# Moving the loads of the turned Toeplitz table (`t_away` to `t2`) from the scalar engine's queue to the sync engine's queue

A Trainium2 kernel in raw Bass, reviewed for correctness before it was run.

## The reference

~~~python
import math
import jax, jax.numpy as jnp
from jax import lax
import numpy as np
D_MODEL = 1024
BATCH = 1
SEQ = 512
DEPTH = 1
DEC_BATCH = 1
DEC_SEQ = 64
PAST_LEN = 512
CHUNK = 64
SSM_WIDTH = D_MODEL
SSM_GROUP = 16
SSM_GROUPS = SSM_WIDTH // SSM_GROUP
SSM_STATE = 64
N_HEADS = 16
HEAD_DIM = 64
N_KV_HEADS = 4
Q_PER_KV = N_HEADS // N_KV_HEADS
ATT_WIDTH = N_HEADS * HEAD_DIM
KV_WIDTH = N_KV_HEADS * HEAD_DIM
WINDOW = 128
WIN_CHUNKS = WINDOW // CHUNK
N_MEM = 256
X_HEADS = 4
X_HEAD_DIM = D_MODEL // X_HEADS
X_WIDTH = X_HEADS * X_HEAD_DIM
D_FF = 4 * D_MODEL
EPS = 1e-6
NEG_INF = -1e30
OFF_Q = SSM_WIDTH
OFF_K = OFF_Q + ATT_WIDTH
OFF_V = OFF_K + KV_WIDTH
OFF_GS = OFF_V + KV_WIDTH
OFF_GA = OFF_GS + D_MODEL
IN_WIDTH = OFF_GA + D_MODEL
kernel_name = "hybrid_s5_swa_streaming_step"
def rmsnorm(x, g):
    x32 = x.astype(jnp.float32)
    y = x32 * lax.rsqrt(jnp.mean(x32 * x32, axis=-1, keepdims=True) + EPS) * g.astype(jnp.float32)
    return y.astype(x.dtype)
def cmul(ar, ai, br, bi):
    return ar * br - ai * bi, ar * bi + ai * br
def alibi_slopes():
    h = jnp.arange(1, N_HEADS + 1, dtype=jnp.float32)
    return jnp.exp2(-8.0 * h / N_HEADS)
def ssm_discretize(a_re, a_im, log_dt, b_re, b_im):
    dt = jnp.exp(log_dt.astype(jnp.float32))[:, None]
    ar = a_re.astype(jnp.float32)
    ai = a_im.astype(jnp.float32)
    mag = jnp.exp(dt * ar)
    abar_re = mag * jnp.cos(dt * ai)
    abar_im = mag * jnp.sin(dt * ai)
    den = ar * ar + ai * ai
    nr = abar_re - 1.0
    ni = abar_im
    f_re = (nr * ar + ni * ai) / den
    f_im = (ni * ar - nr * ai) / den
    br = b_re.astype(jnp.float32)
    bi = b_im.astype(jnp.float32)
    bbar_re, bbar_im = cmul(f_re[..., None], f_im[..., None], br, bi)
    return abar_re, abar_im, bbar_re, bbar_im
def scan_combine(e1, e2):
    a1r, a1i, b1r, b1i = e1
    a2r, a2i, b2r, b2i = e2
    ar, ai = cmul(a2r, a2i, a1r, a1i)
    br, bi = cmul(a2r, a2i, b1r, b1i)
    return ar, ai, br + b2r, bi + b2i
def ssm_block(u, h_re, h_im, disc, c_re, c_im):
    abar_re, abar_im, bbar_re, bbar_im = disc
    bsz, length = u.shape[0], u.shape[1]
    ug = u.reshape(bsz, length, SSM_GROUPS, SSM_GROUP)
    bu_re = jnp.einsum('blgk,gpk->blgp', ug, bbar_re)
    bu_im = jnp.einsum('blgk,gpk->blgp', ug, bbar_im)
    ah_re, ah_im = cmul(abar_re, abar_im, h_re, h_im)
    bu_re = bu_re.at[:, 0].add(ah_re)
    bu_im = bu_im.at[:, 0].add(ah_im)
    a_re = jnp.broadcast_to(abar_re, bu_re.shape)
    a_im = jnp.broadcast_to(abar_im, bu_im.shape)
    _, _, s_re, s_im = lax.associative_scan(scan_combine, (a_re, a_im, bu_re, bu_im), axis=1)
    y = (jnp.einsum('blgp,gkp->blgk', s_re, c_re.astype(jnp.float32))
         - jnp.einsum('blgp,gkp->blgk', s_im, c_im.astype(jnp.float32)))
    return y.reshape(bsz, length, SSM_WIDTH), s_re[:, -1], s_im[:, -1]
def ssm_prompt(u, disc, c_re, c_im):
    bsz, length = u.shape[0], u.shape[1]
    n_chunks = length // CHUNK
    ub = u.reshape(bsz, n_chunks, CHUNK, SSM_WIDTH).transpose(1, 0, 2, 3)
    h0 = jnp.zeros((bsz, SSM_GROUPS, SSM_STATE), jnp.float32)
    def step(carry, u_blk):
        y_blk, hr, hi = ssm_block(u_blk, carry[0], carry[1], disc, c_re, c_im)
        return (hr, hi), y_blk
    (h_re, h_im), y = lax.scan(step, (h0, h0), ub)
    return y.transpose(1, 0, 2, 3).reshape(bsz, length, SSM_WIDTH), h_re, h_im
def band_attention(q, k, v, key_valid, sinks):
    nq, ns = q.shape[2], k.shape[2]
    scores = jnp.einsum('bnqkrd,bnskd->bnkrqs', q, k).astype(jnp.float32) * (HEAD_DIM ** -0.5)
    dist = jnp.abs(WINDOW + jnp.arange(nq)[:, None] - jnp.arange(ns)[None, :]).astype(jnp.float32)
    slopes = alibi_slopes().reshape(N_KV_HEADS, Q_PER_KV)[:, :, None, None]
    scores = scores - slopes * dist
    scores = jnp.where(key_valid[None, :, None, None, None, :], scores, NEG_INF)
    sink = sinks.astype(jnp.float32).reshape(N_KV_HEADS, Q_PER_KV)[:, :, None, None]
    m = jnp.maximum(jnp.max(scores, axis=-1, keepdims=True), sink)
    p = jnp.exp(scores - m)
    denom = jnp.sum(p, axis=-1, keepdims=True) + jnp.exp(sink - m)
    probs = (p / denom).astype(v.dtype)
    return jnp.einsum('bnkrqs,bnskd->bnqkrd', probs, v)
def swa_prompt(q, k, v, sinks):
    bsz, length = q.shape[0], q.shape[1]
    n_chunks = length // CHUNK
    qb = q.reshape(bsz, n_chunks, CHUNK, N_KV_HEADS, Q_PER_KV, HEAD_DIM)
    def band(t):
        tp = jnp.pad(t, ((0, 0), (WINDOW, 0), (0, 0), (0, 0)))
        blocks = tp.reshape(bsz, n_chunks + WIN_CHUNKS, CHUNK, N_KV_HEADS, HEAD_DIM)
        return jnp.concatenate([blocks[:, w:w + n_chunks] for w in range(WIN_CHUNKS + 1)], axis=2)
    key_pos = jnp.arange(n_chunks)[:, None] * CHUNK - WINDOW + jnp.arange(WINDOW + CHUNK)[None, :]
    out = band_attention(qb, band(k), band(v), key_pos >= 0, sinks)
    return out.reshape(bsz, length, ATT_WIDTH), k[:, -WINDOW:], v[:, -WINDOW:]
def swa_sample(q, k, v, cache_k, cache_v, sinks):
    bsz, nq = q.shape[0], q.shape[1]
    kk = jnp.concatenate([cache_k, k], axis=1)
    vv = jnp.concatenate([cache_v, v], axis=1)
    qb = q.reshape(bsz, 1, nq, N_KV_HEADS, Q_PER_KV, HEAD_DIM)
    valid = jnp.ones((1, WINDOW + nq), dtype=bool)
    out = band_attention(qb, kk[:, None], vv[:, None], valid, sinks)
    return out.reshape(bsz, nq, ATT_WIDTH), kk[:, -WINDOW:], vv[:, -WINDOW:]
def cross_attention(h, mk, mv, w_xq, w_xo):
    bsz, length = h.shape[0], h.shape[1]
    q = (h @ w_xq).reshape(bsz, length, X_HEADS, X_HEAD_DIM)
    s = jnp.einsum('blhd,bmhd->bhlm', q, mk).astype(jnp.float32) * (X_HEAD_DIM ** -0.5)
    p = jax.nn.softmax(s, axis=-1).astype(mv.dtype)
    o = jnp.einsum('bhlm,bmhd->blhd', p, mv).reshape(bsz, length, X_WIDTH)
    return o @ w_xo
def layer_forward(x, lp, mem_kv, ssm_h, win_kv):
    bsz, length = x.shape[0], x.shape[1]
    h = rmsnorm(x, lp['norm_mix_pre'])
    z = h @ lp['w_in']
    u, q, k, v, g_s, g_a = jnp.split(z, [OFF_Q, OFF_K, OFF_V, OFF_GS, OFF_GA], axis=-1)
    q = q.reshape(bsz, length, N_HEADS, HEAD_DIM)
    k = k.reshape(bsz, length, N_KV_HEADS, HEAD_DIM)
    v = v.reshape(bsz, length, N_KV_HEADS, HEAD_DIM)
    disc = ssm_discretize(lp['ssm_a_re'], lp['ssm_a_im'], lp['ssm_log_dt'], lp['ssm_b_re'], lp['ssm_b_im'])
    u32 = u.astype(jnp.float32)
    if ssm_h is None:
        y_ssm, h_re, h_im = ssm_prompt(u32, disc, lp['ssm_c_re'], lp['ssm_c_im'])
        att, win_k, win_v = swa_prompt(q, k, v, lp['attn_sinks'])
    else:
        y_ssm, h_re, h_im = ssm_block(u32, ssm_h[0], ssm_h[1], disc, lp['ssm_c_re'], lp['ssm_c_im'])
        att, win_k, win_v = swa_sample(q, k, v, win_kv[0], win_kv[1], lp['attn_sinks'])
    y_ssm = jax.nn.gelu(y_ssm + lp['ssm_d'].astype(jnp.float32) * u32)
    y_ssm = (y_ssm * jax.nn.sigmoid(y_ssm @ lp['w_glu'])).astype(x.dtype)
    mixed = jax.nn.sigmoid(g_s) * (y_ssm @ lp['p_ssm']) + jax.nn.sigmoid(g_a) * (att @ lp['p_att'])
    x = x + rmsnorm(mixed @ lp['w_out'], lp['norm_mix_post'])
    h = rmsnorm(x, lp['norm_x_pre'])
    x = x + rmsnorm(cross_attention(h, mem_kv[0], mem_kv[1], lp['w_xq'], lp['w_xo']), lp['norm_x_post'])
    h = rmsnorm(x, lp['norm_ff_pre'])
    x = x + rmsnorm(jnp.square(jax.nn.relu(h @ lp['w_ff1'])) @ lp['w_ff2'], lp['norm_ff_post'])
    return x, (win_k, win_v, h_re, h_im)
def setup_inputs(seed: int = 0) -> dict:
    key = jax.random.key(seed)
    ks = iter(jax.random.split(key, 48))
    f32 = jnp.float32
    def nrm(shape, scale):
        return jax.random.normal(next(ks), shape, f32) * scale
    def gain():
        return 1.0 + nrm((DEPTH, D_MODEL), 0.05)
    a_im = jnp.pi * jnp.arange(SSM_STATE, dtype=f32)
    return {
        'x_prompt': nrm((BATCH, SEQ, D_MODEL), 1.0),
        'x_sample': nrm((DEC_BATCH, DEC_SEQ, D_MODEL), 1.0),
        'mem_prompt': nrm((BATCH, N_MEM, D_MODEL), 1.0),
        'cache_win_k': nrm((DEPTH, DEC_BATCH, WINDOW, N_KV_HEADS, HEAD_DIM), 1.0),
        'cache_win_v': nrm((DEPTH, DEC_BATCH, WINDOW, N_KV_HEADS, HEAD_DIM), 1.0),
        'state_ssm_re': nrm((DEPTH, DEC_BATCH, SSM_GROUPS, SSM_STATE), 0.3),
        'state_ssm_im': nrm((DEPTH, DEC_BATCH, SSM_GROUPS, SSM_STATE), 0.3),
        'cache_mem_k': nrm((DEPTH, DEC_BATCH, N_MEM, X_HEADS, X_HEAD_DIM), 1.0),
        'cache_mem_v': nrm((DEPTH, DEC_BATCH, N_MEM, X_HEADS, X_HEAD_DIM), 1.0),
        'norm_mix_pre': gain(),
        'norm_mix_post': gain(),
        'w_in': nrm((DEPTH, D_MODEL, IN_WIDTH), D_MODEL ** -0.5),
        'ssm_a_re': -0.5 + nrm((DEPTH, SSM_GROUPS, SSM_STATE), 0.01),
        'ssm_a_im': a_im + nrm((DEPTH, SSM_GROUPS, SSM_STATE), 0.01),
        'ssm_log_dt': jax.random.uniform(next(ks), (DEPTH, SSM_GROUPS), f32, math.log(1e-3), math.log(1e-1)),
        'ssm_b_re': nrm((DEPTH, SSM_GROUPS, SSM_STATE, SSM_GROUP), (2 * SSM_GROUP) ** -0.5),
        'ssm_b_im': nrm((DEPTH, SSM_GROUPS, SSM_STATE, SSM_GROUP), (2 * SSM_GROUP) ** -0.5),
        'ssm_c_re': nrm((DEPTH, SSM_GROUPS, SSM_GROUP, SSM_STATE), SSM_STATE ** -0.5),
        'ssm_c_im': nrm((DEPTH, SSM_GROUPS, SSM_GROUP, SSM_STATE), SSM_STATE ** -0.5),
        'ssm_d': nrm((DEPTH, SSM_WIDTH), 1.0),
        'w_glu': nrm((DEPTH, SSM_WIDTH, SSM_WIDTH), SSM_WIDTH ** -0.5),
        'attn_sinks': nrm((DEPTH, N_HEADS), 0.5),
        'p_ssm': nrm((DEPTH, SSM_WIDTH, D_MODEL), SSM_WIDTH ** -0.5),
        'p_att': nrm((DEPTH, ATT_WIDTH, D_MODEL), ATT_WIDTH ** -0.5),
        'w_out': nrm((DEPTH, D_MODEL, D_MODEL), D_MODEL ** -0.5),
        'norm_x_pre': gain(),
        'norm_x_post': gain(),
        'norm_mem': gain(),
        'w_xq': nrm((DEPTH, D_MODEL, X_WIDTH), D_MODEL ** -0.5),
        'w_xk': nrm((DEPTH, D_MODEL, X_WIDTH), D_MODEL ** -0.5),
        'w_xv': nrm((DEPTH, D_MODEL, X_WIDTH), D_MODEL ** -0.5),
        'w_xo': nrm((DEPTH, X_WIDTH, D_MODEL), X_WIDTH ** -0.5),
        'norm_ff_pre': gain(),
        'norm_ff_post': gain(),
        'w_ff1': nrm((DEPTH, D_MODEL, D_FF), D_MODEL ** -0.5),
        'w_ff2': nrm((DEPTH, D_FF, D_MODEL), D_FF ** -0.5),
    }
def reference(x_prompt, x_sample, mem_prompt, cache_win_k, cache_win_v, state_ssm_re, state_ssm_im,
              cache_mem_k, cache_mem_v, norm_mix_pre, norm_mix_post, w_in, ssm_a_re, ssm_a_im, ssm_log_dt,
              ssm_b_re, ssm_b_im, ssm_c_re, ssm_c_im, ssm_d, w_glu, attn_sinks, p_ssm, p_att, w_out,
              norm_x_pre, norm_x_post, norm_mem, w_xq, w_xk, w_xv, w_xo, norm_ff_pre, norm_ff_post,
              w_ff1, w_ff2):
    params = dict(norm_mix_pre=norm_mix_pre, norm_mix_post=norm_mix_post, w_in=w_in,
                  ssm_a_re=ssm_a_re, ssm_a_im=ssm_a_im, ssm_log_dt=ssm_log_dt, ssm_b_re=ssm_b_re,
                  ssm_b_im=ssm_b_im, ssm_c_re=ssm_c_re, ssm_c_im=ssm_c_im, ssm_d=ssm_d, w_glu=w_glu,
                  attn_sinks=attn_sinks, p_ssm=p_ssm, p_att=p_att, w_out=w_out,
                  norm_x_pre=norm_x_pre, norm_x_post=norm_x_post, norm_mem=norm_mem,
                  w_xq=w_xq, w_xk=w_xk, w_xv=w_xv, w_xo=w_xo,
                  norm_ff_pre=norm_ff_pre, norm_ff_post=norm_ff_post, w_ff1=w_ff1, w_ff2=w_ff2)
    bp = mem_prompt.shape[0]
    xp, xs = x_prompt, x_sample
    wkp, wvp, srp, sip, mkp, mvp = [], [], [], [], [], []
    wks, wvs, srs, sis = [], [], [], []
    for l in range(DEPTH):
        lp = {name: arr[l] for name, arr in params.items()}
        mm = rmsnorm(mem_prompt, lp['norm_mem'])
        mk = (mm @ lp['w_xk']).reshape(bp, N_MEM, X_HEADS, X_HEAD_DIM)
        mv = (mm @ lp['w_xv']).reshape(bp, N_MEM, X_HEADS, X_HEAD_DIM)
        xp, (k_p, v_p, hr_p, hi_p) = layer_forward(xp, lp, (mk, mv), None, None)
        ssm_h = (state_ssm_re[l].astype(jnp.float32), state_ssm_im[l].astype(jnp.float32))
        xs, (k_s, v_s, hr_s, hi_s) = layer_forward(xs, lp, (cache_mem_k[l], cache_mem_v[l]), ssm_h,
                                                  (cache_win_k[l], cache_win_v[l]))
        wkp.append(k_p); wvp.append(v_p); srp.append(hr_p); sip.append(hi_p)
        mkp.append(mk); mvp.append(mv)
        wks.append(k_s); wvs.append(v_s); srs.append(hr_s); sis.append(hi_s)
    y_prompt, y_sample = xp, xs
    win_k_prompt = jnp.stack(wkp)
    win_v_prompt = jnp.stack(wvp)
    ssm_re_prompt = jnp.stack(srp)
    ssm_im_prompt = jnp.stack(sip)
    mem_k_prompt = jnp.stack(mkp)
    mem_v_prompt = jnp.stack(mvp)
    win_k_sample = jnp.stack(wks)
    win_v_sample = jnp.stack(wvs)
    ssm_re_sample = jnp.stack(srs)
    ssm_im_sample = jnp.stack(sis)
    return (y_prompt, y_sample, win_k_prompt, win_v_prompt, ssm_re_prompt, ssm_im_prompt,
            mem_k_prompt, mem_v_prompt, win_k_sample, win_v_sample, ssm_re_sample, ssm_im_sample)
_drawn_inputs = setup_inputs
def setup_inputs(seed=0):
    import zlib
    import numpy as np
    out = dict(_drawn_inputs(seed))
    spreads = {}
    factors = {'ssm_a_re': 54.385, 'attn_sinks': 6.217}
    for name, (base, spread) in spreads.items():
        noise = np.random.default_rng([zlib.crc32(name.encode()), seed]).standard_normal(out[name].shape)
        drawn = base * np.exp(spread * noise) if base else spread * noise
        out[name] = __import__('jax').numpy.asarray(drawn.astype(out[name].dtype))
    for name, factor in factors.items():
        out[name] = (out[name] * factor).astype(out[name].dtype)
    return out
~~~

## The kernel before

This version passed the check below.

Parts that the change does not touch are left out, as marked.

~~~python
import math
from contextlib import ExitStack
import concourse.bass as bass
from concourse import mybir
F32 = mybir.dt.float32
F32R = mybir.dt.float32r
I32 = mybir.dt.int32
ACT = mybir.ActivationFunctionType
ALU = mybir.AluOpType
AX = mybir.AxisListType
P = 128
D = 1024
KT = D // P
TP, TS = 512, 64
TT = TP + TS
HT = TT // 2
EPS = 1e-6
NMEM = 256
CH = 64
NKV, HD = 4, 64
KV = NKV * HD
PAIRS = 32
SB = 4
NB = TT // SB
NBP = TP // SB
PB = 4
MAGIC = 1.5 * 2.0 ** 23
TWO_PI = 2 * math.pi
# ... lines 29 to 31 left out
T_Z, T_PATT, T_GLU, T_PSSM, T_WOUT = 0, 36, 44, 52, 60
T_XK, T_XV, T_XQ, T_XO, T_FF = 68, 76, 84, 92, 100
QUARTERS = 4
T_END = T_FF + 16 * QUARTERS
AHEAD = 3
SSM_SLABS = {m: list(range(12 + 3 * m, 15 + 3 * m)) for m in range(8)}
G_MIX_PRE, G_MIX_POST, G_X_PRE, G_X_POST, G_MEM, G_FF_PRE, G_FF_POST, G_D = range(8)
VEC_ROWS = ("norm_mix_pre", "norm_mix_post", "norm_x_pre", "norm_x_post", "norm_mem", "norm_ff_pre", "norm_ff_post",
# ... lines 40 to 54 left out
def build(nc, a):
    ds = bass.ds
    ctx = ExitStack()
    with ctx:
        def at(off, name, shape, dt=F32):
            with ExitStack() as s:
                if off:
                    s.enter_context(nc.sbuf_tensor(f"below_{name}", [P, off // 4], F32))
                return s.enter_context(nc.sbuf_tensor(name, shape, dt))
# ... lines 64 to 101 left out
        Q0 = Z0 + 8 * TT * 4
        q4 = at(Q0, "q4", [P, 4, TT // CH, 2 * CH])
        K0 = Z0 + 16 * TT * 4
        xin = at(Q0, "xin", [P, 5, D])
# ... lines 106 to 127 left out
        u2 = [nxt("u2_0", [P, PB, NB])]
        toep = [nxt("toep0", [P, CH])]
        assert off[0] <= S0 + 23296
        off[0] = S0 + 23296
# ... lines 132 to 141 left out
        zm.append(nxt("zm2", [P, 2, PB, SB + 1, 16]))
        toep.append(nxt("toep1", [P, CH]))
        ysb = nxt("ysb", [P, PB, NB])
        off[0] = X0 + 10752
# ... lines 146 to 155 left out
        u2.append(at(S0 + 48928, "u2_1", [P, PB, NB]))
        t2 = at(S0 + 51232, "t2", [P, PB, CH])
        dmat = at(4480, "dmat", [P, 8, 16])
        vp = at(S0 + 26624, "vp", [P, 9, KV])
# ... lines 160 to 174 left out
        m1 = at(Q0, "m1", [P, KT, TT])
        eH = at(X0, "eH", [P, KT, 4 * CH], F32R)
        bH = at(S0, "bH", [P, KT, TT], F32R)
        bL = at(S0 + KT * TT * 4, "bL", [P, KT, TT], F32R)
# ... lines 179 to 226 left out
        gp = ctx.enter_context(nc.psum_tensor("gp", [P, 4, 512], F32))
        sp_ = ctx.enter_context(nc.psum_tensor("sp", [P, 4, 512], F32))
        gates = nc.dram_tensor("gates_scratch", (16, P, TT), F32).ap()
        u_away = nc.dram_tensor("u_scratch", (8, P, TT), F32).ap()
        t_away = nc.dram_tensor("t_scratch", (8, P, CH), F32).ap()
        y_away = nc.dram_tensor("y_scratch", (8, P, TT), F32).ap()
        x2_away = nc.dram_tensor("x2_scratch", (P, 4, D), F32).ap()
        def late_slab(k):
            return q4[:, k // 2, 4:9, (k % 2) * CH:(k % 2 + 1) * CH]
        def early_slabs(half):
            return q4[:, :, 0:4, half * CH:half * CH + CH]
        def early(tile, half):
            return tile[:, :, 0:4 * CH].rearrange("p (r h) (n q) -> p h r n q", h=2, q=CH)[:, half]
        def late(tile, k):
            return tile[:, k, 4 * CH:].rearrange("p (n q) -> p n q", q=CH)
        Y0, T0 = 2 * NB, 3 * NB
        v_slot = [sp_[:, :, c * NB:(c + 1) * NB] for c in range(2)]
# ... lines 244 to 246 left out
        def sem(name):
            return ctx.enter_context(nc.semaphore(name))
# ... lines 249 to 294 left out
        u_stored = sem("u_stored")
        t_stored = sem("t_stored")
        y_stored = sem("y_stored")
        u_loaded = [sem(f"u_loaded{i}") for i in range(2)]
        y_loaded = sem("y_loaded")
        xm_cp = sem("xm_cp")
        turned_loaded = sem("turned_loaded")
        earg_ready = sem("earg_ready")
        turns_ready = sem("turns_ready")
# ... lines 304 to 307 left out
        h_ready = sem("h_ready")
        y_ps = sem("y_ps")
        y_evac = sem("y_evac")
        y_mixed = sem("y_mixed")
# ... lines 312 to 396 left out
        UNITS = ("h", 0, 1, 2, 3)
        FF2_BANK = ({"h": gp[:, 0, :], 0: sp_[:, 0, :], 1: sp_[:, 1, :], 2: sp_[:, 2, :], 3: sp_[:, 3, :]},
                    {"h": gp[:, 0, :], 0: gp[:, 1, :], 1: gp[:, 2, :], 2: gp[:, 3, :], 3: sp_[:, 0, :]})
        ROWS = (0, 1, "h", 2, 3)
        FIRST_HALF = {"h": gp[:, 0, :], 0: gp[:, 1, :], 1: gp[:, 2, :], 2: gp[:, 3, :], 3: sp_[:, 0, :]}
        OUT_BANK = ((FIRST_HALF, {0: sp_[:, 1, :], 1: sp_[:, 2, :], "h": sp_[:, 3, :], 2: gp[:, 2, :], 3: gp[:, 3, :]}),
                    (FIRST_HALF, {0: sp_[:, 1, :], 1: sp_[:, 2, :], "h": sp_[:, 3, :], 2: gp[:, 0, :], 3: gp[:, 1, :]}))
        T_OUT = (T_WOUT, T_XO)
        TURN_BANK = (sp_[:, 2:4], sp_[:, 2:4], sp_[:, 2:4], gp[:, 0:2])
        MIX_BANK = (gp[:, 0:2], sp_[:, 2:4], sp_[:, 0:2], sp_[:, 2:4])
        KV_BANK = [[gp[:, 2 * (n % 2) + m, :] for m in range(2)] for n in range(4)]
        FIRST = (gp[:, 2], gp[:, 3], gp[:, 0], gp[:, 1])
        SECOND = (sp_[:, 2], sp_[:, 3], sp_[:, 0], sp_[:, 1])
        PATT_BANK = [(gp[:, j, 0:256], sp_[:, j, 0:320]) for j in range(4)] + \
                    [(gp[:, 2 * (j % 2), 0:256], gp[:, 2 * (j % 2) + 1, 0:320]) for j in range(4)]
        ROW_BANKS = ({0: sp_[:, 0:2], 1: sp_[:, 0:2], "h": sp_[:, 2:4], 2: sp_[:, 0:2], 3: sp_[:, 2:4]},
                     {0: sp_[:, 0:2], 1: sp_[:, 2:4], "h": sp_[:, 0:2], 2: sp_[:, 2:4], 3: sp_[:, 0:2]})
        FF1_PAIR = [[None, None, None, None, "g1", "g0", "s", "g1"]] + [["s", "g0", "g1", "s", "g0", "g1", "s", "g1"]] * 3
        PAIR = {"g0": gp[:, 0:2], "g1": gp[:, 2:4], "s": sp_[:, 2:4]}
# ... lines 416 to 423 left out
        PRODUCTS = ("RA0", "T2", "T1", "RA1", "T3", "RB1", "T4")
        OPERANDS = ("T2", "T1", "RA", "T3", "RB1", "T4")
# ... lines 426 to 448 left out
        PAIR_BANK = ((sp_[:, 2, 0:HT], sp_[:, 3, 0:HT], sp_[:, 1, 0:HT], gp[:, 0, 0:HT]),
# ... lines 450 to 467 left out
            return t[:].rearrange("p a (b c) -> p (a b) c", b=2) if t is not stmp else stmp[:]
        def o_tile(u, c):
            return oh[0:TS, c, :] if u == "h" else oT[:, u, 512 * c:512 * c + 512]
        def s_tile(u):
            return s1[:, u, :]
        row_ps = [sp_[:, 0:2], sp_[:, 2:4], gp[:, 2:4], sp_[:, 0:2], sp_[:, 2:4]]
        IN_X0, IN_ATT, IN_Y, IN_Y2, IN_MIX, IN_FF = (8 * n for n in range(6))
        N_RAW = 16
        ACT_BEFORE = {T_Z: 0, T_PATT: 36, T_GLU: 36, T_PSSM: 44, T_XK: 44, T_XQ: 52}
        DVE_BEFORE = {T_Z: 0, T_PATT: 0, T_GLU: 8, T_PSSM: 8, T_WOUT: 16, T_XK: 16, T_XQ: 16, T_XO: 24, T_FF: 24}
        block = ctx.enter_context(nc.Block())
        @block.sync
        def _(sp):
            def load_w(t, s, src):
                if not isinstance(t, int):
                    sp.wait_ge(wl_done, t - 1)
                elif t >= 2:
                    assert s == raw_slot(t)
                    sp.wait_ge(wl_done, slot_free(t))
                sp.dma_start(wraw[s][:], src).then_inc(w_loaded[s], 16)
            for i, (t0, n) in enumerate(tok):
                src = a["x_prompt"][0, t0:t0 + n, :] if i < 4 else a["x_sample"][0]
                sp.dma_start(xin[0:n, i, :], src).then_inc(x_loaded[i], 16)
                if i in (2, 3):
                    load_w(i - 2, i - 2, w_of["w_in"][:, :, (i - 2) * P:(i - 1) * P])
            for i in range(4):
                sp.dma_start(vecs[8 * i + 32:8 * i + 40, :],
                             a[VEC_ROWS[4 + i]][0].rearrange("(k c) -> k c", c=P)).then_inc(vecs_loaded, 16)
            for i, name in enumerate(("ssm_a_re", "ssm_a_im", None, "state_ssm_re", "state_ssm_im")):
                if name:
                    src = a[name][0] if len(a[name].shape) == 3 else a[name][0, 0]
                    sp.dma_start(st5[:, i, :], src.rearrange("(r g) p -> r (g p)", g=2)).then_inc(st5_loaded, 16)
            sp.dma_start(dz[0:PAIRS, 31, 0:2], a["ssm_log_dt"][0].rearrange("(r g) -> r g", g=2)).then_inc(st5_loaded, 16)
            for c, name in enumerate(("ssm_c_re", "ssm_c_im")):
                sp.dma_start(craw[:, c], a[name][0].rearrange("g k p -> (g k) p").rearrange("(t r) p -> r t p", r=P)) \
                  .then_inc(c_loaded, 16)
            sp.dma_start(braw[:, 0], a["ssm_b_re"][0].rearrange("(r g) p k -> r (g p) k", g=2)).then_inc(b_loaded, 16)
            sp.dma_start(braw[:, 1], a["ssm_b_im"][0].rearrange("(r g) p k -> r (g p) k", g=2)).then_inc(b_loaded, 16)
            for t in range(2, 10):
                load_w(t, t % 2, w_of["w_in"][:, :, t * P:(t + 1) * P])
            with nc.allow_non_contiguous_dma(reason="16 sinks, once"):
                for j in range(2):
                    for par in range(2):
                        src = a["attn_sinks"][0].rearrange("(r j p) -> j p r", j=2, p=2)[j, par]
                        sp.dma_start(sink[64 * j:64 * j + 64, par::2], src.partition_broadcast(64)).then_inc(sink_loaded, 16)
            for n, win in enumerate(("k", "v")):
                sp.dma_start(a[f"win_{win}_sample"][0, 0, 0:64].rearrange("w h d -> w (h d)"),
                             a[f"cache_win_{win}"][0, 0, 64:128].rearrange("w h d -> w (h d)")).then_inc(stored, 16)
            def inputs_by_time(m):
                for b in range(2):
                    for q in range(SB):
                        r = 64 * b + 16 * q
                        sp.dma_start(u2[m % 2][r:r + 16], u_away[m, 64 * b:64 * b + 64, q * NB:(q + 1) * NB]
                                     .rearrange("(w k) c -> k w c", k=16)).then_inc(u_loaded[m % 2], 16)
            def outputs_by_channel(m):
                sp.wait_ge(y_stored, 16 * (m + 1))
                for b in range(2):
                    for jj in range(2):
                        for g in range(2):
                            r = 64 * b + 32 * jj + 16 * g
                            sp.dma_start(z[r:r + 16, m, :].rearrange("k (s c) -> k s c", s=SB),
                                         y_away[m, 64 * jj:64 * jj + 64, (2 * b + g) * NB:(2 * b + g + 1) * NB]
                                         .rearrange("(s k) c -> k s c", k=16)).then_inc(y_loaded, 16)
            for t in range(10, 36):
                load_w(t, t % 2, w_of["w_in"][:, :, t * P:(t + 1) * P])
                if t == 13:
                    sp.wait_ge(coef_ready, 1)
                    sp.wait_ge(u_stored, 16 * 8)
                    inputs_by_time(0)
                    inputs_by_time(1)
                if t >= 20 and (t - 17) % 3 == 0:
                    m = (t - 17) // 3
                    sp.wait_ge(y_ps, m)
                    inputs_by_time(m + 1)
                    outputs_by_channel(m - 1)
            for t0, name in ((T_PATT, "p_att"), (T_GLU, "w_glu"), (T_PSSM, "p_ssm"), (T_WOUT, "w_out"), (T_XK, "w_xk"),
                             (T_XV, "w_xv"), (T_XQ, "w_xq"), (T_XO, "w_xo")):
                for j in range(8):
                    if t0 in (T_WOUT, T_XK, T_XV, T_XO):
                        c, i, w = j // 4, j % 4, raw_slot(t0 + j)
                        if t0 + j == T_XK + 2:
                            sp.wait_ge(gemm_done, T_XK)
                        else:
                            sp.wait_ge(wl_done, slot_free(t0 + j))
                        sp.dma_start(wraw[w][:].rearrange("p (k a) c -> p k (a c)", k=2),
                                     w_of[name][:, 2 * i:2 * i + 2, 512 * c:512 * c + 512]).then_inc(w_loaded[w], 16)
                    else:
                        load_w(t0 + j, j % 2, w_of[name][:, :, j * P:(j + 1) * P])
                    if t0 == T_PATT and j == 2:
                        outputs_by_channel(6)
                    if t0 == T_PATT and j == 0:
                        sp.wait_ge(tab_ps, 8)
                        sp.dma_start(cv[:], a["cache_win_v"][0, 0].rearrange("w h d -> w (h d)")).then_inc(cache_loaded, 16)
                        sp.dma_start(ck[:], a["cache_win_k"][0, 0].rearrange("w h d -> w (h d)")).then_inc(cache_loaded, 16)
                    if t0 == T_PATT and j == 3:
                        flat = "w h d -> w (h d)"
                        sp.wait_ge(va_cp, 3)
                        sp.dma_start(a["win_k_prompt"][0, 0].rearrange(flat), kout[:, 0, :]).then_inc(state_stored, 16)
                        sp.dma_start(a["win_k_sample"][0, 0, 64:128].rearrange(flat), kout[0:TS, 1, :]).then_inc(state_stored, 16)
                        sp.dma_start(a["win_v_prompt"][0, 0].rearrange(flat), vp[:, 6, :]).then_inc(state_stored, 16)
                        sp.dma_start(a["win_v_sample"][0, 0, 64:128].rearrange(flat), vp[0:TS, 8, :]).then_inc(state_stored, 16)
                        for i, n in enumerate(("ssm_re_prompt", "ssm_im_prompt", "ssm_re_sample", "ssm_im_sample")):
                            sp.dma_start(a[n][0, 0].rearrange("(r g) p -> r (g p)", g=2), fout[:, i, :]).then_inc(state_stored, 16)
                        sp.wait_ge(y_evac, 9)
                        sp.dma_start(y_away[7], ysb[:].rearrange("p w c -> p (w c)")).then_inc(y_stored, 16)
                        outputs_by_channel(7)
                    if t0 == T_PATT and j >= 3:
                        load_gate = j - 3
                        if load_gate == 0:
                            for s in range(2):
                                sp.wait_ge(gate_stored[s], 16 * 8)
                            sp.wait_ge(att_done, 9)
                        if load_gate >= 2:
                            sp.wait_ge(gsig_ready, load_gate - 1)
                        sp.dma_start(gate[:, load_gate % 2], gates[8 + load_gate]).then_inc(gate_loaded[load_gate % 2], 16)
                    if t0 == T_GLU and j < 7:
                        n = 5 + j
                        sp.wait_ge(gsig_ready, n - 1)
                        sp.dma_start(gate[:, n % 2], gates[8 + n if n < 8 else n - 8]).then_inc(gate_loaded[n % 2], 16)
                    if t0 == T_GLU and j == 5:
                        sp.wait_ge(gemm_done, T_GLU)
                        for i in range(2):
                            sp.dma_start(memr[i][:], a["mem_prompt"][0, i * P:(i + 1) * P, :]).then_inc(mem_loaded[i], 16)
                    if (t0 == T_PSSM and j >= 6) or (t0 == T_WOUT and j < 2):
                        n = (6 + j if t0 == T_PSSM else 14 + j)
                        sp.wait_ge(gsig_ready, n - 1)
                        sp.dma_start(gate[:, n % 2], gates[n - 8]).then_inc(gate_loaded[n % 2], 16)
                    if t0 == T_WOUT and j == 4:
                        sp.wait_ge(in_l, IN_MIX + KT)
                        for dst, vec, done in ((g1, "norm_mix_post", g1_loaded), (g2, "norm_x_pre", g2_loaded)):
                            sp.dma_start(dst[:], a[vec][0].partition_broadcast(P)).then_inc(done, 16)
                        sp.dma_start(xT[:], a["x_prompt"][0].rearrange("(u p) d -> p u d", p=P)).then_inc(res_loaded, 16)
                        sp.dma_start(xh[0:TS], a["x_sample"][0]).then_inc(res_loaded, 16)
                    if t0 == T_XO and j == 4:
                        sp.wait_ge(xo_ps, 4)
                        for dst, vec, done in ((g3, "norm_x_post", g3_loaded), (g4, "norm_ff_pre", g4_loaded),
                                                (gff, "norm_ff_post", gff_loaded)):
                            sp.dma_start(dst[:], a[vec][0].partition_broadcast(P)).then_inc(done, 16)
                    if t0 == T_XK and j == 4:
                        sp.wait_ge(gemm_done, T_XK)
                        sp.dma_start(smk[:], a["cache_mem_k"][0, 0].rearrange("(m p) h d -> p m (h d)", p=P)).then_inc(smk_loaded, 16)
                    if t0 == T_XQ and j == 5:
                        sp.wait_ge(xnr_ready, 5)
                        sp.dma_start(smv[:], a["cache_mem_v"][0, 0].rearrange("(m p) h d -> p m (h d)", p=P)).then_inc(smv_loaded, 16)
# ... lines 612 to 658 left out
        def _(pool):
# ... lines 660 to 668 left out
            for j in range(2):
                r = slice(64 * j, 64 * j + 64)
                seq(g.iota(disti[r, :], pattern=[[-1, 192]], base=2 * CH, channel_multiplier=1))
            g.tensor_copy(dist[:], disti[:]).then_inc(dist_ready, 1)
            pool.wait_ge(dist_ready, 1)
            g.memset(xm[:], 0.0)
            g.memset(t2[:], 0.0)
            seq(g.memset(fin[:], 0.0))
            def bk(ap, shape):
# ... lines 678 to 703 left out
            def out_table(m):
                if m >= 3:
                    pool.wait_ge(y_ps, m - 2)
                zb = zm[m % 3]
                sh = [P, PB, SB + 1, 16]
# ... lines 709 to 804 left out
        def _(act):
# ... lines 806 to 860 left out
            def evac_z(t, j):
                act.wait_ge(gemm_done, t + 1)
                if 8 <= t < 16:
                    q = q4[:, (t - 8) // 2, :, (t % 2) * CH:(t % 2 + 1) * CH]
                    for h, (n0, n) in enumerate(((0, 4), (4, 5))):
                        last = s_.activation(q[:, n0:n0 + n], gp[:, 2 * (j % 2) + h, 0:n * CH].rearrange("p (n q) -> p n q", q=CH), ACT.Copy)
                    last.then_inc(evac_act, 1)
                elif t < 2:
# ... lines 869 to 887 left out
                act.wait_ge(e_ready, m)
                for i in range(2):
                    for j in range(PB):
                        last = s_.activation(earg[:, i, j * NB:(j + 1) * NB], cidx[:], ACT.Copy,
                                             scale=thl[:, i, PB * m + j:PB * m + j + 1])
                last.then_inc(turns_ready, 1)
            def trig(m):
                act.wait_ge(earg_ready, m + 1)
                if m >= 2:
                    act.wait_ge(h_ready, m - 1)
                for j in range(PB):
                    s_.activation(rho[m % 2][:, j, :], cmask[:], ACT.Copy, scale=thl[:, 2, PB * m + j:PB * m + j + 1])
                seq(s_.activation(earg[:, 1], earg[:, 0], ACT.Abs))
                s_.activation(er[m % 2][:].rearrange("p j c -> p (j c)"), earg[:, 1], ACT.Sin, scale=-TWO_PI, bias=halfpi[:, 0:1])
                s_.activation(earg[:, 1], earg[:, 1], ACT.Sin, scale=-math.pi, bias=halfpi[:, 0:1])
                s_.activation(earg[:, 0], earg[:, 0], ACT.Sin, scale=math.pi).then_inc(trig_ready, 1)
            for t in range(8):
                split_h(t + AHEAD, t + AHEAD)
                if t == 0:
                    evac_z(0, 0)
                    act.wait_ge(st_ps, 1)
                    s_.activation(dz[:, 0:5, :], sp_[:, 3, 0:160].rearrange("p (i r) -> p i r", i=5), ACT.Copy).then_inc(st_cp, 1)
                    act.wait_ge(g_ps, 1)
                    s_.activation(gains[:], sp_[:, 2, 0:64], ACT.Copy).then_inc(g_cp, 1)
                    evac_z(1, 1)
                if t == 1:
                    act.wait_ge(st_ps, 2)
                    for c in range(2):
                        for q in range(2):
                            src = sp_[0:64, 2 * c + q, :].rearrange("p (r g k) -> p g r k", g=2, k=16)
                            for h in range(2):
                                last = s_.activation(ctab[64 * h:64 * h + 64, c, 16 * q:16 * q + 16, :], src[:, h], ACT.Copy)
                    last.then_inc(st_cp, 1)
                    act.wait_ge(st_cp, 2)
                    s_.activation(dz[:, 5], dz[:, 2], ACT.Exp).then_inc(disc_a, 1)
                if t == 2:
                    act.wait_ge(st_ps, 3)
                    s_.activation(btab[:].rearrange("p c k r -> p c (k r)"), sp_[:, 0:2, :], ACT.Copy).then_inc(st_cp, 1)
                    act.wait_ge(disc_v, 1)
                    s_.activation(dz[:, 10], dz[:, 6], ACT.Exp)
                    s_.activation(thl[:, 2], dz[:, 6], ACT.Exp, scale=4.0)
                    s_.activation(dz[:, 11], dz[:, 8], ACT.Sin, scale=0.5)
                    s_.activation(dz[:, 12], dz[:, 9], ACT.Sin, scale=-0.5, bias=halfpi[:, 0:1]).then_inc(disc_a, 1)
                if t >= 2:
                    evac_z(t, t)
                    act.wait_ge(evac_act, t + 1)
                    act.dma_start(u_away[t], z[:, t, :]).then_inc(u_stored, 16)
                if t in (2, 3):
                    act.dma_start(u_away[t - 2], z[:, t - 2, :]).then_inc(u_stored, 16)
                if t == 4:
                    whole_turns(0)
                if t == 5:
                    trig(0)
            whole_turns(1)
            def turned_loads(m):
                if m:
                    act.wait_ge(y_ps, m)
                act.wait_ge(t_stored, 16 * (m + 1))
                for b in range(2):
                    for q in range(SB):
                        r = 64 * b + 16 * q
                        act.dma_start(t2[r:r + 16, :, 16 * q:CH], t_away[m, 64 * b:64 * b + 64, 0:CH - 16 * q]
                                      .rearrange("(w k) c -> k w c", k=16)).then_inc(turned_loaded, 16)
            def xm_copy(m):
                act.wait_ge(x_tab, 2 * m + 2)
                for h in range(2):
                    r = slice(64 * h, 64 * h + 64)
                    last = s_.activation(xm[r, :, :, 16 * h:16 * h + 16].rearrange("p c w k -> p (c w) k"),
                                         xd[r, :, :, :, SB - 1, :].rearrange("p c j b k -> p (c j b) k"), ACT.Copy)
                last.then_inc(xm_cp, 1)
            def xt_copy(m):
                act.wait_ge(tab_ps, m + 1)
                s_.activation(xt[:].rearrange("p c j q -> p (c j) q"), sp_[:, :, 0:P], ACT.Copy).then_inc(xtab_cp, 1)
                if m >= 2:
                    act.wait_ge(t_stored, 16 * (m - 1))
                s_.activation(toep[m % 2][:], sp_[:, 0, T0:T0 + CH], ACT.Copy).then_inc(toep_cp, 1)
            def store_toep(m):
                act.wait_ge(toep_cp, m + 1)
                act.dma_start(t_away[m], toep[m % 2][:]).then_inc(t_stored, 16)
            def y_copy(m):
                act.wait_ge(y_ps, m + 1)
                if m:
                    act.wait_ge(y_stored, 16 * m)
                s_.activation(ysb[:], y_slot, ACT.Copy).then_inc(y_evac, 1)
                act.wait_ge(y_evac, m + 2)
                act.dma_start(y_away[m], ysb[:].rearrange("p w c -> p (w c)")).then_inc(y_stored, 16)
            def evac_gate(t, j, n):
                act.wait_ge(gemm_done, t + 1)
                if not isinstance(n, int) or n >= 2:
                    act.wait_ge(gate_stored[j % 2], 8 * (n - j % 2))
                s_.activation(halves(sq[:, j % 2]), result(j), ACT.Copy).then_inc(evac_act, 1)
                act.wait_ge(evac_act, t + 1)
                act.dma_start(gates[ds(n, 1)].rearrange("o p c -> p (o c)"), sq[:, j % 2]).then_inc(gate_stored[j % 2], 16)
            def z_out(t):
                if t < 20:
                    evac_z(t, t)
                else:
                    evac_gate(t, t, t - 20)
            def ssm_step(m):
                for i, t in enumerate(SSM_SLABS[m]):
                    if i == 1 and m:
                        y_copy(m - 1)
                    split_h(t + AHEAD, t + AHEAD)
                    if i == 1:
                        xm_copy(m + 1)
                        if m < 6:
                            products(m + 2)
                        xt_copy(m + 1)
                    z_out(t)
                    if i == 0 and m < 6:
                        whole_turns(m + 2)
                    if i == 1:
                        turned_loads(m)
                        store_toep(m + 1)
                if m < 6:
                    trig(m + 2)
            for t in range(8, 12):
                split_h(t + AHEAD, t + AHEAD)
                z_out(t)
                if t == 8:
                    xm_copy(0)
                if t == 9:
                    xt_copy(0)
                    store_toep(0)
            trig(1)
            for m in range(7):
                ssm_step(m)
            def values(i):
                s_.activation(vp[:, 2 * i:2 * i + 2, :], sp_[:, 2 * (i % 2):2 * (i % 2) + 2, 0:KV], ACT.Copy)
            def by_half(ap):
                return ap.rearrange("p (h c) -> p h c", h=2)
            a35, b35, c35 = SSM_SLABS[7]
            split_h(a35 + AHEAD, a35 + AHEAD)
            z_out(a35)
            y_copy(6)
            turned_loads(7)
            split_h(b35 + AHEAD, b35 + AHEAD)
            act.wait_ge(va_ps, 1)
            act.wait_ge(kx_ready, 2)
            act.wait_ge(h_ready, 8)
            values(0)
            values(1)
            s_.activation(by_half(kout[:, 0, :]), sp_[:, 0:2, KV:KV + P], ACT.Copy)
            s_.activation(ks[:, :, 0:128], sp_[:, 2:4, KV:KV + P], ACT.Copy).then_inc(va_cp, 1)
            z_out(b35)
            s_.activation(ks[:, :, 128:192], z[:, 16:18, TP:TT], ACT.Copy).then_inc(va_cp, 1)
            act.wait_ge(va_ps, 2)
            values(2)
            values(3)
            s_.activation(by_half(vp[:, 8, :]), sp_[:, 0:2, KV:KV + P], ACT.Copy)
            s_.activation(by_half(kout[0:TS, 1, :]), sp_[0:TS, 2:4, KV:KV + P], ACT.Copy)
            s_.activation(fout[:], sp_[0:PAIRS, :, KV + P:512], ACT.Copy).then_inc(va_cp, 1)
            split_h(c35 + AHEAD, c35 + AHEAD)
            s_.activation(rms[:, 0, 0:1], eps[:], ACT.Exp)
            z_out(c35)
            def soften(n, b, c0, half):
                if half == 0:
                    act.wait_ge(m_ready, n + 1)
                for i in range(4 * half, 4 * half + 4):
                    row = sc[b][:, i, :] if c0 < 128 else sc[b][:, i, 0:64] if i % 2 else sc[b][:, i, 128:192]
                    last = s_.activation(row, row, ACT.Exp, bias=negm[:, b, i:i + 1],
                                         accum_out=den[:, b, i:i + 1])
                if half:
                    last.then_inc(p_ready, 1)
                    s_.activation(esink[:, b, :], esink[:, b, :], ACT.Exp).then_inc(es_ready, 1)
            def band_step(n, b, wide=True, c0=0):
                for h in range(2):
                    if wide:
                        act.wait_ge(pt_ps, 2 * n + h + 1)
                        s_.activation(pta[b][:, 4 * h:4 * h + 4, :],
                                      sp_[:, 0, :].rearrange("p (i c) -> p i c", i=4), ACT.Copy).then_inc(pta_cp, 1)
                    if c0 is not None:
                        soften(n + 1, 1 - b, c0, h)
                act.wait_ge(inv_ps, n + 1)
                if not isinstance(n, int) or n:
                    act.wait_ge(att_done, n)
                s_.activation(inv[:].rearrange("p r c -> p (r c)"), sp_[:, 3, :], ACT.Copy).then_inc(inv_cp, 1)
            for half in range(2):
                soften(0, 0, 128, half)
            band_step(0, 0, wide=False, c0=64)
            band_step(1, 1)
            with act.Fori(1, 3) as i:
                for b in range(2):
                    band_step(2 * i + b, b)
            def early_h(half):
                act.wait_ge(att_done, 4)
                act.wait_ge(y_ps, 8)
                act.wait_ge(y_stored, 16 * 8)
                s_.activation(early(eH, half), early_slabs(half), ACT.Copy).then_inc(eh_ready, 1)
            early_h(0)
# ... lines 1078 to 1382 left out
        def _(dve):
# ... lines 1384 to 1540 left out
            def scan_and_turn(m):
# ... lines 1542 to 1549 left out
                if m:
                    dve.wait_ge(y_ps, m)
                v.tensor_tensor(rot[:, 0], rot[:, 1], er[b][:], ALU.mult)
                seq(v.scalar_tensor_tensor(rot[:, 2], rot[:, 3], 2.0, ei[b][:], ALU.mult, ALU.mult))
# ... lines 1554 to 1560 left out
            def last_y():
                dve.wait_ge(y_ps, 8)
                dve.wait_ge(y_stored, 16 * 7)
                v.tensor_copy(ysb[:], y_slot).then_inc(y_evac, 1)
# ... lines 1565 to 2006 left out
        def _(pe):
# ... lines 2008 to 2101 left out
            def table(m):
# ... lines 2103 to 2113 left out
                for j in range(PB):
                    r = slice(32 * j, 32 * j + 32)
                    mm(sp_[r, 0, T0:T0 + CH], xm[:, 0, 2 * (j % 2) + j // 2, :], zm[m % 3][:, 0, j, 0:SB, :].rearrange("p s k -> p (s k)"),
                       start=True, stop=False, tile_position=(0, 32 * j))
                for j in range(PB):
                    r = slice(32 * j, 32 * j + 32)
                    mm(sp_[r, 0, T0:T0 + 16], ident[:, r], dmat[:, m, :], start=False, stop=False, tile_position=(0, 32 * j))
                for j in range(PB):
                    r = slice(32 * j, 32 * j + 32)
                    last = mm(sp_[r, 0, T0:T0 + CH], xm[:, 1, 2 * (j % 2) + j // 2, :], zm[m % 3][:, 1, j, 0:SB, :].rearrange("p s k -> p (s k)"),
                              start=False, stop=True, tile_position=(0, 32 * j))
                last.then_inc(tab_ps, 1)
# ... lines 2126 to 2137 left out
            MIXED, SAME = ((1, 0), (0, 1)), ((0, 0), (1, 1))
# ... lines 2139 to 2148 left out
            def inputs_of(m, first, regions):
                for b, g in regions:
                    for jj in range(2):
                        r, o = slice(64 * b, 64 * b + 64), slice(64 * jj, 64 * jj + 64)
                        last = mm(sp_[o, 2 * b + g, Y0:Y0 + NB], t2[r, 2 * jj + g, :], u2[m % 2][r, 2 * jj + g, :],
                                  start=first, stop=not first, tile_position=(64 * b, 64 * jj))
                return last
# ... lines 2156 to 2162 left out
            def from_inputs(m, first):
                pe.wait_ge(turned_loaded, 16 * 8 * (m + 1))
                if first:
                    inputs_of(m, True, MIXED).then_inc(y_mixed, 1)
# ... lines 2167 to 2170 left out
            def outputs(m):
# ... lines 2172 to 2174 left out
                from_states(m, True)
                from_inputs(m, False).then_inc(y_ps, 1)
            z_slab(8, 0)
            z_slab(9, 1)
# ... lines 2179 to 2203 left out
            def k_keys(n, c0):
                c = slice(CH * n - 2 * CH + c0, CH * n + CH)
                return lambda kv, par: (z[:, 16 + kv // 2, c] if kv % 2 == par else kx[:, kv // 2, c])
            def sample_keys(kv, par):
# ... lines 2208 to 2216 left out
            def first_turns():
# ... lines 2218 to 2220 left out
                for i in range(4):
                    for h in range(2):
                        tr(sp_[:, i, h * P:(h + 1) * P], z[:, 18 + h, CH * i:CH * i + P], ident[:])
                for h in range(2):
                    tr(sp_[:, h, KV:KV + P], z[:, 16 + h, TP - P:TP], ident[:])
                    last = tr(sp_[:, 2 + h, KV:KV + P], ck[:, h * P:(h + 1) * P], ident[:])
                last.then_inc(va_ps, 1)
            def last_turns():
                pe.wait_ge(va_cp, 1)
                pe.wait_ge(h_ready, 8)
                for i in range(4):
                    for h in range(2):
                        tr(sp_[:, i, h * P:(h + 1) * P], z[:, 18 + h, CH * (4 + i):CH * (4 + i) + P], ident[:])
                for h in range(2):
                    tr(sp_[0:TS, h, KV:KV + P], z[:, 18 + h, TP:TT], ident[:])
# ... lines 2236 to 2239 left out
                for h in range(2):
                    last = mm(sp_[TS:P, h, KV:KV + P], z[:, 18 + h, 0:CH], ident[:], start=True, stop=True, tile_position=(0, 64))
                last.then_inc(va_ps, 1)
            for m in range(7):
# ... lines 2244 to 2251 left out
            band_scores(1, 1, 64, k_keys(1, 64))
            from_states(7, False).then_inc(y_ps, 1)
            def spread_inverse(n, b):
                pe.wait_ge(rdenx_ready, n + 1)
# ... lines 2256 to 2597 left out
            EV = DVE_BEFORE[T_FF]
# ... lines 2599 to 2699 left out
_INS = ["x_prompt", "x_sample", "mem_prompt", "cache_win_k", "cache_win_v", "state_ssm_re", "state_ssm_im",
# ... lines 2701 to 2704 left out
_OUTS = [("y_prompt", (1, 512, 1024)), ("y_sample", (1, 64, 1024)), ("win_k_prompt", (1, 1, 128, 4, 64)),
# ... lines 2706 to 2709 left out
def kernel(**inputs):
# ... lines 2711 to 2715 left out
    for name in _INS:
        arr = np.ascontiguousarray(inputs[name])
        arrays[f"in_{name}"] = arr
        aps[name] = nc.dram_tensor(f"in_{name}", arr.shape, mybir.dt.from_np(arr.dtype), kind="ExternalInput").ap()
    for name, shape in _OUTS:
        aps[name] = nc.dram_tensor(f"out_{name}", shape, F32, kind="ExternalOutput").ap()
# ... lines 2722 to 2725 left out
~~~

## The change

The scalar engine evacuates PSUM, splits weights and builds tables during the state-space steps, and it also issued eight DMAs per step to spread the Toeplitz table from `t_away` into `t2`. The change hands these loads to the sync engine, which already streams weights and loads `u2`. For m = 1 to 6 they now follow `inputs_by_time` and share its wait on `y_ps`. The scalar engine keeps only the store of each table and no longer stalls on the store's round trip to DRAM.

~~~diff
--- before.py
+++ after.py
@@ -518,8 +518,15 @@
                     for q in range(SB):
                         r = 64 * b + 16 * q
                         sp.dma_start(u2[m % 2][r:r + 16], u_away[m, 64 * b:64 * b + 64, q * NB:(q + 1) * NB]
                                      .rearrange("(w k) c -> k w c", k=16)).then_inc(u_loaded[m % 2], 16)
+            def turned_loads(m):
+                sp.wait_ge(t_stored, 16 * (m + 1))
+                for b in range(2):
+                    for q in range(SB):
+                        r = 64 * b + 16 * q
+                        sp.dma_start(t2[r:r + 16, :, 16 * q:CH], t_away[m, 64 * b:64 * b + 64, 0:CH - 16 * q]
+                                     .rearrange("(w k) c -> k w c", k=16)).then_inc(turned_loaded, 16)
             def outputs_by_channel(m):
                 sp.wait_ge(y_stored, 16 * (m + 1))
                 for b in range(2):
                     for jj in range(2):
@@ -534,12 +541,15 @@
                     sp.wait_ge(coef_ready, 1)
                     sp.wait_ge(u_stored, 16 * 8)
                     inputs_by_time(0)
                     inputs_by_time(1)
+                if t == 16:
+                    turned_loads(0)
                 if t >= 20 and (t - 17) % 3 == 0:
                     m = (t - 17) // 3
                     sp.wait_ge(y_ps, m)
                     inputs_by_time(m + 1)
+                    turned_loads(m)
                     outputs_by_channel(m - 1)
             for t0, name in ((T_PATT, "p_att"), (T_GLU, "w_glu"), (T_PSSM, "p_ssm"), (T_WOUT, "w_out"), (T_XK, "w_xk"),
                              (T_XV, "w_xv"), (T_XQ, "w_xq"), (T_XO, "w_xo")):
                 for j in range(8):
@@ -553,8 +563,10 @@
                                      w_of[name][:, 2 * i:2 * i + 2, 512 * c:512 * c + 512]).then_inc(w_loaded[w], 16)
                     else:
                         load_w(t0 + j, j % 2, w_of[name][:, :, j * P:(j + 1) * P])
                     if t0 == T_PATT and j == 2:
+                        sp.wait_ge(y_ps, 7)
+                        turned_loads(7)
                         outputs_by_channel(6)
                     if t0 == T_PATT and j == 0:
                         sp.wait_ge(tab_ps, 8)
                         sp.dma_start(cv[:], a["cache_win_v"][0, 0].rearrange("w h d -> w (h d)")).then_inc(cache_loaded, 16)
@@ -938,17 +950,8 @@
                     whole_turns(0)
                 if t == 5:
                     trig(0)
             whole_turns(1)
-            def turned_loads(m):
-                if m:
-                    act.wait_ge(y_ps, m)
-                act.wait_ge(t_stored, 16 * (m + 1))
-                for b in range(2):
-                    for q in range(SB):
-                        r = 64 * b + 16 * q
-                        act.dma_start(t2[r:r + 16, :, 16 * q:CH], t_away[m, 64 * b:64 * b + 64, 0:CH - 16 * q]
-                                      .rearrange("(w k) c -> k w c", k=16)).then_inc(turned_loaded, 16)
             def xm_copy(m):
                 act.wait_ge(x_tab, 2 * m + 2)
                 for h in range(2):
                     r = slice(64 * h, 64 * h + 64)
@@ -996,9 +999,8 @@
                     z_out(t)
                     if i == 0 and m < 6:
                         whole_turns(m + 2)
                     if i == 1:
-                        turned_loads(m)
                         store_toep(m + 1)
                 if m < 6:
                     trig(m + 2)
             for t in range(8, 12):
@@ -1019,9 +1021,8 @@
             a35, b35, c35 = SSM_SLABS[7]
             split_h(a35 + AHEAD, a35 + AHEAD)
             z_out(a35)
             y_copy(6)
-            turned_loads(7)
             split_h(b35 + AHEAD, b35 + AHEAD)
             act.wait_ge(va_ps, 1)
             act.wait_ge(kx_ready, 2)
             act.wait_ge(h_ready, 8)
~~~

## The check

The check is the build for the chip, then a run in the instruction-level simulator with its race detector on. The run must end, and the outputs must be finite and agree with the reference within bounds. The ways it can end:

A. it passes
B. a data race: two accesses to the same memory (SBUF, PSUM or DRAM) that nothing orders, a PSUM bank conflict among them
C. a semaphore race: a wait that different increments can meet, or an increment or clear that is not ordered with a wait and can change what the wait sees
D. deadlock or hang: instructions wait on each other for ever, whether the build finds the cycle, the simulator stops, or the run times out
E. NaN or inf turns up in an output or on the way
F. wrong values: finite, but they differ from the reference by more than the check allows
G. a read of memory that was never written or still holds another tile's data, or an access out of bounds
H. the build refuses the kernel: no space, an operand or instruction that the hardware rules do not allow, or a check of the builder such as low-precision accumulation
I. the chip stops the program with an error

## The review, before the run

**`t2`, overwritten while in use.** PE reads it in `inputs_of`. The sync engine writes it after `sp.wait_ge(y_ps, m)` for m = 1..6 and after the added `sp.wait_ge(y_ps, 7)` for m = 7. For m = 1..7 the previous reader, `outputs(m - 1)`, signals `y_ps` on its last input matmul. The Pool memset of `t2` reaches sync through the output tables, `tab_ps`, `xt_copy(0)` and `t_stored`. Safe.

**`turned_loaded`.** Each step adds 8 × 16 = 128, and PE waits for `16 * 8 * (m + 1)`. The next batch is issued only after `y_ps` m + 1, hence after that wait. Eight calls remain: slab 16, slabs 20, 23, ..., 35, and `T_PATT` j == 2. Safe.

**Deadlock.**
- `turned_loads(m)` comes after `load_w(17 + 3m)` (slab 16 for m = 0). That load needs the raw slot of slab 15 + 3m, which the scalar engine splits at its slab 12 + 3m.
- The old version issued the loads after `z_out(13 + 3m)`, so PE's `outputs(m)` must come later than that slab.
- `store_toep(m)` belongs to step m - 1 and needs nothing later from sync.
- For m = 7, `store_toep(7)` is in step 6 and `y_ps` 7 comes from `outputs(6)`. The hidden vector-engine order around slab 36 is the only open point.

No cycle found.

**`y_ps` on the scalar engine.** The removed wait is still covered there, because `y_copy(m - 1)` waits for the same value in the same step.

**`t_stored`, the place that deserves the least trust.** One semaphore counts all eight stores `act.dma_start(t_away[m], toep[m % 2][:])`.

Formerly each step ran `turned_loads(m)`, with `act.wait_ge(t_stored, 16 * (m + 1))`, directly before `store_toep(m + 1)` on the same engine. Store m had landed before store m + 1 was issued, so one store at most was in flight.

That wait now sits on the sync engine. What the scalar engine knows when it issues store m + 1 in `ssm_step(m)`, i == 1:
- `xt_copy(m + 1)` waits `16 * m`, so at best it covers stores 0..m-1. For m = 0 there is no wait at all.
- `y_copy(m - 1)` and `split_h(16 + 3m)` show only that sync has passed `turned_loads(m - 1)`, which again covers 16m.
- `gemm_done` 14 + 3m and `tab_ps` m + 2 precede `outputs(m)` on PE, so they say nothing about store m.

Sync's wait for store m lies after `load_w(17 + 3m)`, and the first load that carries that knowledge back is `load_w(18 + 3m)`, at the scalar engine's next step. For m = 0 the wait follows `load_w(16)`, and `split_h(16)` needs only that load. Stores m and m + 1 can therefore both be outstanding.

With numbers: store 0 is issued at slab 9 and store 1 at slab 13, with no wait on store 0 between them. Sync then waits `t_stored >= 16` to read `t_away[0]`, and store 1's 16 can meet it as well as store 0's. The Trainium skill (DMA: Bandwidth & Descriptors) says that DMAs on one queue do not complete in order, and asks for one semaphore per in-flight slot.

The same ambiguity reaches `toep`. `xt_copy(2)` overwrites `toep[0]` after `t_stored >= 16`, which store 1 could supply while store 0 is still reading. In simulated time store 0 probably lands first and the values come out right, but nothing in the program orders it.

The rest of the kernel avoids this pattern. `w_loaded`, `u_loaded`, `gate_stored` and `gate_loaded` have one semaphore per slot, and `y_copy` waits `16 * m` before the next `y_stored` store.

**Shapes, dtypes, numerics.** The access patterns are copied unchanged, without cast or transpose, so the sync queue can carry them. Arithmetic is untouched. The never-loaded part of `t2` keeps its zeros.

**Chances.** A 19%, B 7%, C 66%, D 5%, E 0.5%, F 1%, G 0.5%, H 0.5%, I 0.5%.

Forecast: C

## The result

The version failed with a semaphore race.

~~~text
SemaphoreRace: Activation (I-1416) increments semaphore 158:t_stored from 16 to 32 and is not ordered after SP (I-127)'s wait for it >= 16, which can be met by Activation (I-1358) (incremented it to 16) and also by this update: on hardware the wait may pass after either.
~~~

## The repair

A later version passed the same check. Against the failing version:

~~~diff
--- before.py
+++ after.py
@@ -960,18 +960,20 @@
                 last.then_inc(xm_cp, 1)
             def xt_copy(m):
                 act.wait_ge(tab_ps, m + 1)
                 s_.activation(xt[:].rearrange("p c j q -> p (c j) q"), sp_[:, :, 0:P], ACT.Copy).then_inc(xtab_cp, 1)
                 if m >= 2:
                     act.wait_ge(t_stored, 16 * (m - 1))
                 s_.activation(toep[m % 2][:], sp_[:, 0, T0:T0 + CH], ACT.Copy).then_inc(toep_cp, 1)
             def store_toep(m):
                 act.wait_ge(toep_cp, m + 1)
+                if m:
+                    act.wait_ge(turned_loaded, 16 * 8 * m)
                 act.dma_start(t_away[m], toep[m % 2][:]).then_inc(t_stored, 16)
             def y_copy(m):
                 act.wait_ge(y_ps, m + 1)
                 if m:
                     act.wait_ge(y_stored, 16 * m)
                 s_.activation(ysb[:], y_slot, ACT.Copy).then_inc(y_evac, 1)
                 act.wait_ge(y_evac, m + 2)
                 act.dma_start(y_away[m], ysb[:].rearrange("p w c -> p (w c)")).then_inc(y_stored, 16)
             def evac_gate(t, j, n):
~~~

## Why

**The lines.** Every store of the table signals one semaphore: `act.dma_start(t_away[m], toep[m % 2][:]).then_inc(t_stored, 16)`. The reader of that table waits with `wait_ge(t_stored, 16 * (m + 1))` inside `turned_loads(m)`.

Before the change, that wait ran on the scalar engine, and `ssm_step(m)` called `turned_loads(m)` directly before `store_toep(m + 1)`. Store m had therefore landed before store m + 1 was issued. The value 16(m + 1) could come only from stores 0 to m.

The change moves the wait to the sync engine and leaves the store where it was. Nothing shown on the scalar engine now holds store m + 1 back until that wait has passed.

**The first collision, counted out.**
- Store 0 is issued by `store_toep(0)` at slab 9.
- Store 1 is issued by `store_toep(1)` in `ssm_step(0)`, i == 1, slab 13. Before it, `xt_copy(1)` skips its `t_stored` wait, because `if m >= 2` is false.
- The last weight slab needed before store 1 is that of `split_h(13 + 3)`, which is slab 16. Sync runs `load_w(16)` first and `turned_loads(0)` after it, so that split shows nothing about sync's wait.
- The next load, slab 17, does follow `turned_loads(0)`, but the scalar engine needs it only after store 1. The ordering arrives one slab too late.

Sync's wait for `t_stored >= 16` thus has two possible suppliers: store 0 and store 1.

The message says the same. Among the lines shown, only these stores increment `t_stored`, 16 each, so I-1358, which brought it to 16, is store 0. I-1416, which takes it from 16 to 32, is store 1. I-127 is the wait in `turned_loads(0)`, the only wait of SP in the lines shown for `t_stored` to reach 16. In the simulated run store 0 was the one that brought the count to 16; the objection is that nothing forces that order.

Later trips have the same shape. Sync's wait for store m comes after `load_w(17 + 3 * m)`, while store m + 1 needs no slab beyond 16 + 3m. The message names only the first pair.

**The repair.** It adds two lines in `store_toep`:

`if m:` / `act.wait_ge(turned_loaded, 16 * 8 * m)`

Each `turned_loads` call adds 8 × 16 = 128 to `turned_loaded`, and call m (m of 1 or more) starts only after `y_ps` m, which PE signals after its own wait for 128m. So 128m is reached only when the loads of calls 0 to m - 1 have all completed. Sync issued the last of those after passing its wait for 16m. Store m is therefore ordered after that wait, and only stores 0 to m - 1 can have supplied 16m.

This is a cure. One table store is in flight at a time again, so the shared count is unambiguous. It also clears the reuse of `toep`: when `xt_copy(2)` waits for 16 before overwriting `toep[0]`, the scalar engine has already learned, before store 1, that store 0 landed.

No other line changes. The `y_ps` waits on sync, the order of the loads and the `t2` access patterns stay as they were, and they passed with the repair.

**Not settled.** The repair waits for the loads, which is more than the landing of store m - 1. With a narrower `act.wait_ge(t_stored, 16 * m)` at the same place, store m could not be what brings the count to 16m, but store m would still not be ordered after sync's wait, which is what the message names. It is not run, so whether the check accepts it is unknown. No timing is shown, so how much of the scalar engine's old stall returns is unknown.

## On a chip

It could do harm on a chip. The Trainium skill (DMA: Bandwidth & Descriptors) reports that two DMAs in flight on one semaphore can fill a count with early completions of the later one while data of the earlier is still missing, so sync could load stale parts of `t_away[0]` into `t2` and spoil the outputs. Four slabs of work separate stores 0 and 1, so it would need a late store 0; no chip run is shown.

## The review in hindsight

The review was right in cause and letter. The deciding step was to ask what the removed wait had done for the code beside it, beyond guarding the loads: "Store m had landed before store m + 1 was issued, so one store at most was in flight."

It then looked for a replacement in five things the scalar engine knows at slab 13 + 3m: the wait in `xt_copy`, `y_copy`, the weight slab of `split_h`, `gemm_done` and `tab_ps`. It found that the weight loads carry the ordering back only after store m + 1 has been issued. The numbers it gave for stores 0 and 1 against `t_stored >= 16` match the message exactly: the increment from 16 to 32 and the wait for 16.

The review cleared `t2` and `turned_loaded` first and found no cycle. The repaired version keeps the accesses to `t2` and the increments of `turned_loaded`, adds one wait on `turned_loaded`, and passed.

## What to carry to other kernels

When a wait moves from one engine to another, list what it ordered on the old engine, including instructions that merely followed it in program order. For a semaphore that several DMAs increment in turn, with a wait for each one's count, check that DMA m + 1 cannot be issued until the wait for DMA m has passed or DMA m is known to have landed; the message here asks for the first. If it can, gate the issue, as this repair does, or follow the skill's rule of one semaphore per in-flight slot. Count which later load or signal carries the ordering back: here, for stores 0 and 1, it came one slab too late.
